# A change to a kernel

A Trainium2 kernel in raw Bass. Each change is traced through the code before it is run; then its result is given, and at the end why.

## The inputs

From the reference program:

~~~python
D_MODEL = 1024
BATCH = 1
SEQ = 1024
DEPTH = 1
N_MIXERS = 2
N_ATTN_LAYERS = (DEPTH + N_MIXERS - 1) // N_MIXERS
N_CONV_LAYERS = DEPTH // N_MIXERS
HEAD_DIM = 64
N_Q_HEADS = D_MODEL // HEAD_DIM
N_KV_HEADS = 4
GQA_GROUP = N_Q_HEADS // N_KV_HEADS
WINDOW = 128
Q_DIM = N_Q_HEADS * HEAD_DIM
KV_DIM = N_KV_HEADS * HEAD_DIM
QKV_DIM = Q_DIM + 2 * KV_DIM
NUM_BUCKETS = 32
MAX_EXACT = NUM_BUCKETS // 2
MAX_DISTANCE = 128
CONV_CHANNELS = D_MODEL
CONV_WIDTH = 31
N_EXPERTS = 32
TOP_K = 4
D_EXPERT = D_MODEL
SWIGLU_LIMIT = 7.0
SWIGLU_ALPHA = 1.702
EXPERT_BLOCK = 128
NORM_EPS = 1e-5
NEG_INF = -1e30
kernel_name = "hybrid_swa_conformer_moe_adaln"
_drawn_inputs = setup_inputs
def setup_inputs(seed: int = 0) -> dict:
    key = jax.random.key(seed)
    ks = jax.random.split(key, 32)
    D, E, F = D_MODEL, N_EXPERTS, D_EXPERT
    nrm = lambda k, shape, s: jax.random.normal(k, shape, jnp.float32) * s
    return {
        "x": nrm(ks[0], (BATCH, SEQ, D), 1.0),
        "c": nrm(ks[1], (BATCH, D), 1.0),
        "w_mod": nrm(ks[2], (DEPTH, D, 6 * D), 0.5 * D ** -0.5),
        "b_mod": nrm(ks[3], (DEPTH, 6 * D), 0.02),
        "norm_mix_g": 1.0 + nrm(ks[4], (DEPTH, D), 0.02),
        "norm_ffn_g": 1.0 + nrm(ks[5], (DEPTH, D), 0.02),
        "attn_w_qkv": nrm(ks[6], (N_ATTN_LAYERS, D, QKV_DIM), D ** -0.5),
        "attn_b_qkv": nrm(ks[7], (N_ATTN_LAYERS, QKV_DIM), 0.02),
        "attn_w_o": nrm(ks[8], (N_ATTN_LAYERS, Q_DIM, D), Q_DIM ** -0.5),
        "attn_b_o": nrm(ks[9], (N_ATTN_LAYERS, D), 0.02),
        "attn_sinks": nrm(ks[10], (N_ATTN_LAYERS, N_Q_HEADS), 0.5),
        "rel_bias_table": nrm(ks[11], (NUM_BUCKETS, N_Q_HEADS), 0.5),
        "conv_w_in": nrm(ks[12], (N_CONV_LAYERS, D, 2 * CONV_CHANNELS), D ** -0.5),
        "conv_b_in": nrm(ks[13], (N_CONV_LAYERS, 2 * CONV_CHANNELS), 0.02),
        "conv_w_dw": nrm(ks[14], (N_CONV_LAYERS, CONV_WIDTH, CONV_CHANNELS), CONV_WIDTH ** -0.5),
        "conv_b_dw": nrm(ks[15], (N_CONV_LAYERS, CONV_CHANNELS), 0.02),
        "conv_ln_g": 1.0 + nrm(ks[16], (N_CONV_LAYERS, CONV_CHANNELS), 0.02),
        "conv_ln_b": nrm(ks[17], (N_CONV_LAYERS, CONV_CHANNELS), 0.02),
        "conv_w_out": nrm(ks[18], (N_CONV_LAYERS, CONV_CHANNELS, D), CONV_CHANNELS ** -0.5),
        "conv_b_out": nrm(ks[19], (N_CONV_LAYERS, D), 0.02),
        "router_w": nrm(ks[20], (DEPTH, D, E), D ** -0.5),
        "router_b": nrm(ks[21], (DEPTH, E), 0.01),
        "moe_w_in": nrm(ks[22], (DEPTH, E, D, 2 * F), D ** -0.5),
        "moe_b_in": nrm(ks[23], (DEPTH, E, 2 * F), 0.02),
        "moe_w_out": nrm(ks[24], (DEPTH, E, F, D), F ** -0.5),
        "moe_b_out": nrm(ks[25], (DEPTH, E, D), 0.02),
        "final_norm_g": 1.0 + nrm(ks[26], (D,), 0.02),
    }
def setup_inputs(seed=0):
    import zlib
    import numpy as np
    out = dict(_drawn_inputs(seed))
    spreads = {}
    factors = {'norm_mix_g': 8.0,
     'norm_ffn_g': 3.404,
     'attn_b_qkv': 6.055,
     'attn_b_o': 5.728,
     'attn_sinks': 59.876,
     'router_b': 21.902,
     'moe_b_in': 8.0,
     'moe_b_out': 41.676,
     'final_norm_g': 7.717}
    for name, (base, spread) in spreads.items():
        noise = np.random.default_rng([zlib.crc32(name.encode()), seed]).standard_normal(out[name].shape)
        drawn = base * np.exp(spread * noise) if base else spread * noise
        out[name] = __import__('jax').numpy.asarray(drawn.astype(out[name].dtype))
    for name, factor in factors.items():
        out[name] = (out[name] * factor).astype(out[name].dtype)
    return out
~~~

## The kernel

This version passes the check below. Parts that the changes do not touch are left out, as marked.

~~~python
import numpy as np
import concourse.bass as bass
from concourse import mybir
from contextlib import ExitStack
P = 128
D = 1024
SEQ = 1024
KT = D // P
TT = SEQ // P
HD = 64
NQ, NKV, GRP = 16, 4, 4
QKV = 1536
NBUCKET = 32
E = 32
# ... lines 15 to 18 left out
UNITS = TT * NKV
# ... lines 20 to 27 left out
PIECE = 4096
NPIECE = 6
NRUN = 4
# ... lines 31 to 34 left out
V_BMOD, V_GMIX, V_GFFN, V_BQKV, V_BO, V_N = 0, 48, 56, 64, 76, 84
# ... lines 36 to 41 left out
    return sum(wide_count if wide(q) else narrow_count for q in range(r))
def turns(r):
    return [(a, 2 if P + 32 * a < WIDTHS[r] else 1, q) for a in range(P // 32) if 32 * a < WIDTHS[r] for q in range(P // 32)]
def program(nc, x, c, w_mod, vecs, w_qkv, w_o, sinks, rel_table, router_w, router_b,
# ... lines 46 to 51 left out
    AX = mybir.AxisListType
    ctx = ExitStack()
    with ctx:
        def sb(name, shape, dt=f32):
            return ctx.enter_context(nc.sbuf_tensor(name, shape, dt))
        def sem(name):
            return ctx.enter_context(nc.semaphore(name))
# ... lines 59 to 64 left out
        ring = sb("ring", [P, NPIECE * PIECE])
        xr = sb("xr", [P, TT, D])
# ... lines 67 to 74 left out
        late = 2 * PIECE
# ... lines 76 to 102 left out
        xn2 = U[:, 0:2048].rearrange("p (b n) -> p b n", b=2)
        h2T = U[:, 2048:4096].rearrange("p (b k n) -> p b k n", b=2, k=KT)
# ... lines 105 to 154 left out
        yg = ring[:, 0:NYG * TOPK * D].rearrange("p (b j n) -> p b j n", b=NYG, j=TOPK)
        outb = ring[:, 16384:18432].rearrange("p (b n) -> p b n", b=2)
        junk3 = ring[:, 18432:19456]
        ident = sb("ident", [P, P])
        ones = sb("ones", [P, P])
# ... lines 160 to 164 left out
        modT = sb("modT", [P, 48])
# ... lines 166 to 169 left out
        Af = sb("Af", [P, KT])
# ... lines 171 to 179 left out
        rstd = sb("rstd", [P, 3 * TT + 2])
# ... lines 181 to 183 left out
        row_w, row_base, row_iota, row_rank = slots[:, 0:E], slots[:, E:2 * E], slots[:, 2 * E:4 * E], slots[:, 4 * E:5 * E]
        experts = vecr[0:1, 0:E].bitcast(i32)
# ... lines 186 to 191 stand in the diff
        e_i = U[:, 15744:15744 + E].bitcast(i32)
        e_f = sb("e_f", [P, E])
# ... lines 194 to 200 left out
        lg = sb("lg", [P, E])
# ... lines 202 to 210 left out
        ps = ctx.enter_context(nc.psum_tensor("ps", [P, 8 * 512], f32))
        def bank(b, n=1):
# ... lines 213 to 219 stand in the diff
        s_v = sem("dve_chain"); s_a = sem("act_chain")
        s_pl = sem("place_row_ready"); s_cs = sem("sigmoid_c"); s_ca = sem("silu_c")
# ... lines 222 to 233 left out
        s_rec = sem("denominators_ready"); s_gt = sem("gated_ready"); s_dg = sem("diag_ready"); s_bc = sem("broadcast_product"); s_gB = sem("gates_broadcast"); s_xb = sem("x_plus_bias")
        s_op = sem("o_product"); s_x1 = sem("x1_ready"); s_sq2 = sem("squares2_done"); s_rstd2 = sem("rstd2_ready"); s_xn2 = sem("xn2_ready")
        s_xnd = [sem(f"xn_stored{b}") for b in range(2)]; s_x2 = sem("xn2_transposed"); s_h2a = sem("h2T_ready")
# ... lines 237 to 245 left out
        s_wl = [sem(f"piece_loaded{p}") for p in range(NPIECE)]
# ... lines 247 to 277 left out
            else:
                eng.wait_ge(s_qa, by_act.index(n) + 1)
# ... lines 280 to 307 stand in the diff
            return bank(1) if n == len(o_parts) - 1 else bank(7 - 2 * (n % 2))
        def q_bank(n):
# ... lines 310 to 312 left out
        def load_piece(eng, e, p, done):
            eng.dma_start(piece(p).rearrange("p (q n) -> p q n", q=NRUN),
                          moe_w[bass.ds(e, 1), p].rearrange("o q p n -> (o p) q n")).then_inc(done, 16)
        def load_runs(eng, e, p, first, end, done):
            eng.dma_start(piece(p).rearrange("p (q n) -> p q n", q=NRUN)[:, first:end, :],
                          moe_w[bass.ds(e, 1), p, first:end].rearrange("o q p n -> (o p) q n")).then_inc(done, 16)
# ... lines 319 to 331 left out
        def _(sp):
# ... lines 333 to 341 left out
            def load_x(t):
                sp.dma_start(xr[:, t, :], x[t * P:(t + 1) * P, :]).then_inc(s_x[t], 16)
# ... lines 344 to 365 left out
            sp.dma_start(bias_rows_d, rowsR.rearrange("h (o n) -> h o n", o=1).to_broadcast([NQ, P, RROW])).then_inc(s_Rd, 16)
# ... lines 367 to 378 left out
            def store_normed(t):
                sp.wait_ge(s_xn2, t + 1)
                sp.dma_start(xn_d[t * P:(t + 1) * P, :], xn2[:, t % 2, :]).then_inc(s_xnd[t % 2], 16)
            def store_x1(t):
                sp.wait_ge(s_x1, parts_to[t])
                sp.dma_start(acc_d[t * P:(t + 1) * P, :], xr[:, t, :]).then_inc(s_x1d, 16)
            sp.wait_ge(s_x1, parts_to[0])
            for b in range(2):
                sp.dma_start(acc_d[SEQ + b * P:SEQ + (b + 1) * P, :], xr[:, 0, :]).then_inc(s_x1d, 16)
            for t in range(TT - 2):
                store_x1(t)
                store_normed(t)
            sp.wait_ge(s_pv, UNITS)
            sp.wait_ge(s_sadd, UNITS)
            mb_v = moe_b.rearrange("(e i v) p -> v e i p", e=E, v=4)
            for v in range(4):
                sp.dma_start(mb4[v * E:(v + 1) * E, :].rearrange("e (i p) -> e i p", p=P), mb_v[v]).then_inc(s_mb, 16)
# ... lines 396 to 403 stand in the diff
                e = sp.value_load(experts[:, r:r + 1], min_val=0, max_val=E - 1)
                for p in range(NPIECE):
                    if r:
# ... lines 407 to 417 stand in the diff
            for t in range(TT):
                sp.dma_start(xr[:, t, :], acc_d[t * P:(t + 1) * P, :]).then_inc(s_x[t], 16)
            for t in range(TT):
                sp.wait_ge(s_ob, t + 1)
                sp.dma_start(out[t * P:(t + 1) * P, :], xr[:, t, :]).then_inc(s_st[t % 2], 16)
# ... lines 423 to 427 left out
            with sp.If(n_more >= 1):
# ... lines 429 to 436 left out
                for t in range(TT):
                    sp.dma_start(xr[:, t, :], acc_d[t * P:(t + 1) * P, :]).then_inc(s_x[t], 16)
# ... lines 439 to 444 left out
        def _(pool):
            pc = [0]
            def link(ins):
                pc[0] += 1
                ins.then_inc(s_p, 1)
                pool.wait_ge(s_p, pc[0])
            pool.memset(mhalf[:, :], -0.5)
            pool.memset(ones[:, :], 1.0)
            pool.memset(cpad, 0.0)
            link(pool.memset(ident[:, :], 0.0))
            pool.iota(places_i, pattern=[[1, IDS]], base=0, channel_multiplier=0)
            pool.affine_select(out=ident[:, :], in_=ident[:, :], compare_op=ALU.not_equal, fill=1.0,
                               base=0, pattern=[[-1, P]], channel_multiplier=1)
            pool.affine_select(out=tri[:, :], in_=ones[:, :], compare_op=ALU.is_gt, fill=0.0,
# ... lines 459 to 462 left out
            def rstd_of(first, n):
                link(pool.tensor_scalar(var[:, first:first + n], ss[:, first:first + n], 1.0 / D, EPS, ALU.mult, ALU.add))
                return pool.tensor_tensor(out=rstd[:, first:first + n], in0=var[:, first:first + n],
                                          in1=mhalf[:, 0:n], op=ALU.pow)
            for t in range(TT):
# ... lines 468 to 470 left out
                pool.tensor_scalar(scale_x[:, t, :], ident[:, :], rstd[:, t:t + 1], None, ALU.mult).then_inc(s_xn, 1)
            pool.wait_ge(s_gB, 1)
            for t in range(TT):
                pool.tensor_tensor(out=xr[:, t, :], in0=xr[:, t, :], in1=gboB, op=ALU.add).then_inc(s_xb, 1)
            for n in range(TT):
                pool.wait_ge(s_sq2, n + 1)
                rstd_of(TT + n, 1).then_inc(s_rstd2, 1)
            for b in range(2):
                pool.wait_ge(s_xnd[b], TT // 2 * 16)
# ... lines 480 to 551 left out
            with pool.If(n_more >= 1):
# ... lines 553 to 566 left out
                with pool.Fori(0, NOVER) as i:
                    with pool.If(i < n_more):
# ... lines 569 to 575 left out
                        pool.indirect_dma_start(out=xg[:, 0, :], out_offset=None, in_=xn_d,
                                                in_offset=bass.IndirectOffsetOnAxis(ap=idx_o, axis=0)).then_inc(s_og, 16)
# ... lines 578 to 590 left out
        def _(act):
            ac = [0]
            def link(ins):
                ac[0] += 1
                ins.then_inc(s_a, 1)
                act.wait_ge(s_a, ac[0])
            act.dma_start(table[:, :], rel_table).then_inc(s_small, 16)
            act.dma_start(bucketR, bucket_rows).then_inc(s_small, 16)
            act.dma_start(fillR, window_fill).then_inc(s_small, 16)
# ... lines 600 to 602 left out
            act.activation(vecT[:, :], bank(6)[:, 0:V_N], ACT.Copy).then_inc(s_vecT, 1)
            def squares(t):
# ... lines 605 to 607 left out
                act.activation(junk1, xr[:, t, :], ACT.Square, accum_out=ss[:, t:t + 1]).then_inc(s_sq, 1)
# ... lines 609 to 622 left out
            act.dma_start(bvB[:, :], vecs.rearrange("r n -> (r n)")[(V_BQKV + 10) * P:(V_BQKV + 12) * P]
                           .partition_broadcast(P)).then_inc(s_bv, 16)
            act.dma_start(sinkB[:, :], sinks.partition_broadcast(P)).then_inc(s_bv, 16)
# ... lines 626 to 628 left out
            def exps(u):
                act.wait_ge(s_nm, u + 1)
                for r in range(GRP):
                    act.activation(scores[:, u % 2, r, P:], scores[:, u % 2, r, P:], ACT.Exp,
                                   bias=negm[:, u % 2, r:r + 1], accum_out=rs[:, u % 2, r:r + 1])
                act.activation(es[:, u % 2, :], dsk[:, u % 2, :], ACT.Exp).then_inc(s_exp, 1)
            def normalise(u):
                act.wait_ge(s_rec, u + 1)
                for r in range(GRP):
                    last = act.activation(scores[:, u % 2, r, P:], scores[:, u % 2, r, P:], ACT.Copy,
                                          scale=rec[:, u % 2, r:r + 1])
                last.then_inc(s_nrm, 1)
            for n in by_act:
                kind, m, h = groups[n]
                act.wait_ge(s_qkv, n + 1)
                if kind == "k":
                    for z in range(2):
                        part = slice(64 * z, 64 * z + 64)
                        last = act.activation(kT[part, 2 * m + z, h * 512:h * 512 + 512], group_bank(n)[part, :], ACT.Identity,
                                              bias=vecT[part, V_BQKV + 8 + m:V_BQKV + 9 + m])
                else:
                    if m == 0:
                        act.wait_ge(s_msum, NMOD)
                    last = act.activation(qT[:, 0, m, :], group_bank(n), ACT.Identity, scale=0.125, bias=bq8[:, m:m + 1])
# ... lines 653 to 659 left out
                elif n == 1:
                    for t in range(5, TT):
                        tile_evacuate(t)
            def attn_evacuate(u):
                b, g = u // NKV, u % NKV
                act.wait_ge(s_pv, u + 1)
                act.activation(attnT[:, 2 * g:2 * g + 2, b * P:(b + 1) * P],
                               bank(6)[:, 0:256].rearrange("p (m n) -> p m n", m=2), ACT.Copy).then_inc(s_at, 1)
            def squares2(t):
                act.wait_ge(s_x1, parts_to[t])
                if t:
                    act.wait_ge(s_sq2, t)
                act.activation(junk2, xr[:, t, :], ACT.Square, accum_out=ss[:, TT + t:TT + t + 1]).then_inc(s_sq2, 1)
            def h2_evacuate(t, h):
# ... lines 674 to 683 stand in the diff
                    act.dma_start(wr[:, :, :], router_w.rearrange("(k p) n -> p k n", p=P)).then_inc(s_router, 16)
                if 1 <= u < UNITS:
# ... lines 686 to 692 stand in the diff
                if u - 1 in q_late:
                    m, z = q_late[u - 1]
                    act.wait_ge(s_qkv, len(groups) + u)
                    act.activation(qT[:, 1, m, z * 256:z * 256 + 256], q_bank(u - 1)[:, 0:256], ACT.Identity, scale=0.125,
                                   bias=bq8[:, m:m + 1])\
# ... lines 698 to 703 stand in the diff
                act.wait_ge(s_xtp, q + 1)
                n = WIDTHS[0]
                for k in (2 * q, 2 * q + 1):
                    at = k % 2 * 256
                    last = act.activation(xT[:, k, 0:n], bank(first_bank[q])[:, at:at + n], ACT.Identity,
                                          scale=Af[:, k:k + 1], bias=modT[:, 24 + k:25 + k])
                last.then_inc(s_xT, 1)
            def rows_scale(r, first, end):
                act.wait_ge(s_xv, r)
                for k in range(first, end):
# ... lines 714 to 718 left out
                    last = act.activation(columns_of(r)[:, k, 0:WIDTHS[r]], rows, ACT.Identity, scale=Af[:, k:k + 1],
                                          bias=modT[:, 24 + k:25 + k])
                if end == KT:
                    last.then_inc(s_xT, 1)
            def final_squares(t):
                act.wait_ge(s_x[t], 32)
                if t:
                    act.wait_ge(s_sq3, t)
                act.activation(junk5, xr[:, t, :], ACT.Square, accum_out=ss[:, 16 + t:17 + t]).then_inc(s_sq3, 1)
            def slot(r):
                n = WIDTHS[r]
                for j in range(8):
                    act.wait_ge(s_gr, r * 8 + j + 1)
                    act.activation(sbuf_[:, j % 2, 0:n], gbuf[:, j % 2, 0:n], ACT.Sigmoid, scale=1.702)\
                        .then_inc(s_sg, 1)
                    if r == E - 1 and j >= 4:
                        final_squares(j - 4)
                    if r % 2 and r + 1 < E:
# ... lines 737 to 748 stand in the diff
            act.wait_ge(s_lg, TT)
            for q in range(0, FIRST_ROUNDS, 2):
# ... lines 751 to 756 left out
            for h in range(2):
                half = slice(h * 512, h * 512 + 512)
                act.wait_ge(s_ye, gathers[LAST_SLOT] + h + 1)
                act.activation(junk5[0:n, half], ysb[0:n, 0, half], ACT.Square, scale=D ** -0.5,
# ... lines 761 to 763 left out
            with act.If(n_more >= 1):
                with act.Fori(0, NOVER) as i:
                    with act.If(i < n_more):
                        act.wait_ge(s_ox, i * 1 + 1)
                        for k in range(KT):
                            last = act.activation(xT[:, k, 0:P], bank(4 + k // 4)[:, k % 4 * P:(k % 4 + 1) * P], ACT.Identity,
                                                  scale=Af[:, k:k + 1], bias=modT[:, 24 + k:25 + k])
                        last.then_inc(s_oxT, 1)
                        for j in range(8):
                            act.wait_ge(s_ogr, i * 8 + j + 1)
                            act.activation(sbuf_[:, j % 2, 0:P], gbuf[:, j % 2, 0:P], ACT.Sigmoid, scale=1.702).then_inc(s_osg, 1)
                        for m in range(8):
                            act.wait_ge(s_omm, i * 16 + 8 + m + 1)
                            act.activation(yT[:, m, 0:P], bank(m % 4)[:, 0:P], ACT.Identity, scale=modT[:, 40 + m:41 + m],
                                           bias=bias_now[:, 16 + m:17 + m]).then_inc(s_ome, 1)
                for t in range(TT):
# ... lines 780 to 782 left out
                    act.activation(junk3, xr[:, t, :], ACT.Square, accum_out=ss[:, 16 + t:17 + t]).then_inc(s_sq3, 1)
        @block.vector
        def _(dve):
            vc = [0]
            def link(ins):
                vc[0] += 1
                ins.then_inc(s_v, 1)
                dve.wait_ge(s_v, vc[0])
# ... lines 791 to 805 left out
            dve.wait_ge(s_small, 48)
# ... lines 807 to 851 left out
            dve.wait_ge(s_bv, 32)
# ... lines 853 to 870 left out
            link(dve.tensor_tensor(out=gbo[:, :], in0=modT[:, 16:24], in1=vecT[:, V_BO:V_BO + 8], op=ALU.mult))
            dve.wait_ge(s_qkv, by_dve[-1] + 1)
            for n in range(2 * KT):
                k = n % KT
                col = modT[:, 16 + k:17 + k] if n < KT else gbo[:, k:k + 1]
                dve.tensor_scalar(diag[:, n, :], ident[:, :], col, None, ALU.mult).then_inc(s_dg, 1)
            link(dve.tensor_tensor(out=key_mask[:, 0, :], in0=tri[:, :], in1=ident[:, :], op=ALU.add))
# ... lines 878 to 883 left out
            def scores_in(u):
# ... lines 885 to 896 left out
                link(dve.tensor_reduce(out=mx[:, u % 2, :], in_=wrapped, axis=AX.X, op=ALU.max))
# ... lines 898 to 901 left out
            def probs_out(u):
# ... lines 903 to 906 left out
                for v in range(2 if u // NKV else 1):
                    last = dve.tensor_tensor(out=probsT[:, u % 2, v, :].rearrange("p (h n) -> p h n", h=GRP), in0=src,
                                             in1=key_mask[:, v:v + 1, :].to_broadcast([P, GRP, P]), op=ALU.mult)
# ... lines 910 to 914 left out
            def o_gate(n):
                _, t, lo, hi = o_parts[n]
                dve.wait_ge(s_op, n + 1)
                if n:
                    dve.wait_ge(s_x1, n)
                dve.tensor_tensor(out=gated[:, 0:hi - lo], in0=o_bank(n)[:, 0:hi - lo], in1=gmB[:, lo:hi], op=ALU.mult).then_inc(s_gt, 1)
            def residual(n):
                _, t, lo, hi = o_parts[n]
                dve.wait_ge(s_gt, n + 1)
                dve.wait_ge(s_xb, t + 1)
                dve.tensor_tensor(out=xr[:, t, lo:hi], in0=xr[:, t, lo:hi], in1=gated[:, 0:hi - lo], op=ALU.add).then_inc(s_x1, 1)
# ... lines 926 to 940 stand in the diff
                link(dve.tensor_copy(here, idx8[:, 0:TOPK]))
                link(dve.tensor_tensor(out=onehot,
                                       in0=here.rearrange("p (j o) -> p j o", o=1).to_broadcast([P, TOPK, E]),
                                       in1=e_f[:, :].rearrange("p (o e) -> p o e", o=1).to_broadcast([P, TOPK, E]),
                                       op=ALU.is_equal))
                dve.tensor_reduce(out=mask[:, t % 2, :], in_=onehot.rearrange("p j e -> p e j"), axis=AX.X,
                                  op=ALU.add).then_inc(s_mask, 1)
            def count(t):
# ... lines 949 to 952 left out
                    dve.tensor_copy(macc[:, 0, :], mask[:, 0, :]).then_inc(s_macc, 1)
                dve.wait_ge(s_macc, t + 1)
# ... lines 955 to 967 stand in the diff
                link(dve.tensor_tensor(out=ohp[:, :, :], in0=onehot,
                                       in1=choice_bank(t)[:, 0:E].rearrange("p (o e) -> p o e", o=1).to_broadcast([P, TOPK, E]),
                                       op=ALU.mult))
                link(dve.tensor_reduce(out=here, in_=ohp[:, :, :], axis=AX.X, op=ALU.add))
# ... lines 972 to 974 left out
            def add_list(t):
                dve.wait_ge(s_list, t + 1)
                src = bank(3)[:, 288:288 + IDS]
                if t:
                    ins = dve.tensor_tensor(out=ids_f, in0=src, in1=ids_f, op=ALU.add)
                else:
                    ins = dve.tensor_copy(ids_f, src)
                ins.then_inc(s_idf, 1)
                dve.wait_ge(s_idf, t + 1)
            scores_in(0)
            for u in range(STEPS):
                if 1 <= u <= UNITS and u - 1 not in waits_late:
                    probs_out(u - 1)
                if u < UNITS and u - 1 not in waits_late:
                    denominators(u)
                if u + 1 < UNITS:
                    scores_in(u + 1)
                if u - 1 in o_at:
                    o_gate(o_at[u - 1])
                    residual(o_at[u - 1])
                if u in place_at:
                    places(place_at[u])
                if u in waits_late:
# ... lines 998 to 1019 stand in the diff
            link(dve.tensor_scalar(keycol4, bank(2)[:, 288:289], float(E), p_e[:, 0:1], ALU.mult, ALU.subtract))
            link(dve.scalar_tensor_tensor(out=junk4, in0=keyrow, scalar=keycol4, in1=ones[:, 0:E], op0=ALU.is_gt, op1=ALU.mult,
# ... lines 1022 to 1024 left out
            add_list(TT - 1)
# ... lines 1026 to 1031 left out
            dve.tensor_tensor(out=perm_diag, in0=perm4.rearrange("p (o e) -> p o e", o=1).to_broadcast([P, 4, E]),
                              in1=in_group.rearrange("p (v o) -> p v o", o=1).to_broadcast([P, 4, E]), op=ALU.mult).then_inc(s_perm, 1)
            link(dve.tensor_tensor(out=gates[:, :, :], in0=top8[:, :, 0:TOPK],
                                   in1=top8[:, :, 0:1].to_broadcast([P, TT, TOPK]), op=ALU.subtract))
# ... lines 1036 to 1059 left out
            link(dve.tensor_tensor(out=biasT[:, 16:24, :], in0=bsrc[:, 16:24, :],
                                   in1=modT[:, 40:48].rearrange("p (n o) -> p n o", o=1).to_broadcast([P, 8, E]), op=ALU.mult))
# ... lines 1062 to 1070 left out
            dve.tensor_scalar(dg[:, 1, :], ident[0:E, 0:E], thrcol, None, ALU.mult)
            dve.tensor_scalar(dg[:, 2, :], ident[0:E, 0:E], ovrcol, None, ALU.mult).then_inc(s_plt, 1)
# ... lines 1073 to 1258 left out
        def _(pe):
            pe.wait_ge(s_const, 1)
            pe.wait_ge(s_vec, 16)
            pe.transpose(bank(6)[:, 0:V_N], vecr[:, :], ident[0:V_N, 0:V_N]).then_inc(s_vT, 1)
# ... lines 1263 to 1302 left out
            pe.wait_ge(s_small, 48)
# ... lines 1304 to 1330 left out
            for n, (kind, m, h) in enumerate(groups):
# ... lines 1332 to 1352 left out
                for piece_n in mod_after.get(n, ()):
                    mod_products(piece_n)
                for b in gates_after.get(n, ()):
                    pe.wait_ge(s_modT, NMOD)
                    pe.wait_ge(s_dg, b + 1)
                    pe.matmul(bank(4, 4)[:, b * P:(b + 1) * P], ones[:, :], diag[:, b, :], start=True, stop=True)\
# ... lines 1359 to 1362 left out
            def probs_transpose(u):
# ... lines 1364 to 1366 left out
                for place in range(GRP):
                    last = pe.transpose(bank(4)[:, place * P:(place + 1) * P], scores[:, u % 2, place, P:], ident[:, :])
# ... lines 1369 to 1383 left out
            def o_product(n):
                _, t, lo, hi = o_parts[n]
                if t == 0:
                    pe.wait_ge(s_wo[lo // 512], 16)
                pe.wait_ge(s_at, 4 * t + 4)
# ... lines 1389 to 1395 stand in the diff
                    last = pe.matmul(o_bank(n)[:, 0:hi - lo], attnT[:, k, t * P:(t + 1) * P], wo[:, k, lo:hi],
                                     start=(k == 0), stop=(k == KT - 1))
                last.then_inc(s_op, 1)
            def q_product(m, z):
                if m or z:
                    pe.wait_ge(s_qa, len(by_act) + 2 * m + z - 1)
                for k in range(KT):
                    last = pe.matmul(q_bank(2 * m + z)[:, 0:256], wq[:, k, m * P:(m + 1) * P], hT[:, k, 512 + z * 256:768 + z * 256],
# ... lines 1404 to 1427 stand in the diff
                last.then_inc(s_lg, 1)
            def ranks(t):
                pe.wait_ge(s_mask, t + 1)
                last = pe.matmul(choice_bank(t)[:, 0:E], tri[:, :], mask[:, t % 2, :], start=True, stop=(t == 0))
                if t:
                    last = pe.matmul(choice_bank(t)[:, 0:E], ones[:, :], macc[:, t - 1, :], start=False, stop=True)
# ... lines 1434 to 1438 left out
                                     start=True, stop=True)
                last.then_inc(s_list, 1)
# ... lines 1441 to 1448 stand in the diff
                if 1 <= u <= UNITS:
                    pv_product(u - 1)
                if u + 2 < UNITS:
                    scores_product(u + 2)
                if u in q_late:
                    q_product(*q_late[u])
                if u in o_at:
# ... lines 1456 to 1472 stand in the diff
            for j in range(TOPK):
                last = pe.matmul(bank(2)[j * E:(j + 1) * E, 288:289], macc[:, TT - 1, :], ones[:, 0:1], start=True, stop=True)
            last.then_inc(s_cnt, 1)
            keep_busy(1)
# ... lines 1477 to 1482 left out
            keep_busy(1)
# ... lines 1484 to 1489 left out
            keep_busy(1)
            pe.wait_ge(s_plt, 1)
            pe.matmul(bank(3)[0:E, 160:161], tri[0:E, 0:E], nbcol, start=True, stop=True)
            pe.matmul(bank(3)[0:1, 161:162], nbcol, ones[0:E, 0:1], start=True, stop=True).then_inc(s_plp, 1)
            keep_busy(2)
            pe.wait_ge(s_plt, 2)
            pe.matmul(bank(3)[:, 192:288], ones[0:E, :], dg.rearrange("p v e -> p (v e)"), start=True, stop=True).then_inc(s_plp, 1)
            pe.wait_ge(s_plt, 3)
            pe.matmul(bank(2)[0:1, 0:64], slotcol, member, start=True, stop=True)
            pe.matmul(bank(2)[0:1, 64:128], ones[0:E, 0:1], places_o, start=True, stop=True).then_inc(s_plp, 1)
            def first_rows_transpose():
                for b, rows in blocks(0):
# ... lines 1502 to 1505 left out
                    for q in range(4):
                        for k in (2 * q, 2 * q + 1):
                            last = pe.transpose(bank(first_bank[q])[:, k % 2 * 256 + b * P:k % 2 * 256 + b * P + P],
                                                xg[:, b, k * P:(k + 1) * P], ident[:, :])
                        if b:
                            last.then_inc(s_xtp, 1)
            def last_rows_back(h):
                r, n = LAST_SLOT, WIDTHS[LAST_SLOT]
                pe.wait_ge(s_me, r * 8 + 4 * h + 4)
                for m in range(4 * h, 4 * h + 4):
                    last = pe.transpose(bank(h)[0:n, (m % 4) * P:(m % 4 + 1) * P], yT[:, m, 0:n], ident[:, :])
                last.then_inc(s_ytp, 1)
            def slot(r):
# ... lines 1519 to 1527 left out
                for j in range(8):
                    if r == 0 and j == 0:
                        pe.wait_ge(s_wl[0], 16)
                    elif j % 2 == 0:
                        pe.wait_ge(s_wl[j // 2], loads_of(r, j // 2))
                    if r or j >= 4:
# ... lines 1534 to 1540 stand in the diff
                def down_product(m, k):
                    w = piece(4 + m // 4).rearrange("p (k n) -> p k n", k=KT)
                    for lo, hi in parts:
# ... lines 1544 to 1546 left out
                pe.wait_ge(s_wl[4], loads_of(r, 4))
# ... lines 1548 to 1560 left out
                pe.wait_ge(s_wl[5], loads_of(r, 5))
# ... lines 1562 to 1568 left out
            keep_busy(1)
# ... lines 1570 to 1576 left out
            with pe.If(n_more >= 1):
                pe.wait_ge(s_lst, 32)
                pe.sem_inc(s_ofree, 1)
                with pe.Fori(0, NOVER) as i:
                    with pe.If(i < n_more):
                        pe.wait_ge(s_og, i * 16 + 16)
                        for k in range(KT):
                            last = pe.transpose(bank(4 + k // 4)[:, k % 4 * P:(k % 4 + 1) * P], xg[:, 0, k * P:(k + 1) * P],
                                                ident[:, :])
# ... lines 1586 to 1630 left out
def kernel(x, c, w_mod, b_mod, norm_mix_g, norm_ffn_g, attn_w_qkv, attn_b_qkv, attn_w_o, attn_b_o,
# ... lines 1632 to 1639 left out
    ins = {
# ... lines 1641 to 1646 left out
        "moe_b": np.concatenate([np.asarray(moe_b_in)[0].reshape(E, 16, P), np.asarray(moe_b_out)[0].reshape(E, 8, P)],
                                axis=1).reshape(E * 24, P),
# ... lines 1649 to 1662 left out
~~~

## The check

Each version is built for the chip and then run in the instruction-level simulator with its race detector on. The run must end, and the outputs must be finite and agree with the reference within bounds. A version can fail by a data race, a semaphore race, a deadlock, NaN or inf, wrong values, a read of memory that it has not written, or a refusal by the build. The simulator fills memory that was never written with NaN and refuses most reads of bytes that still belong to an earlier tile.

## Change 1, to the kernel above

~~~diff
--- before.py
+++ after.py
@@ -186,6 +186,8 @@
         n_over = vecr[0:1, E:E + 1].bitcast(i32)
         brB = sb("brB", [P, E])
         wr = sb("wr", [P, KT, E])
+        wr_shift = sb("wr_shift", [P, E])
+        wr_parts = ring[:, late + 2304:late + 2560].rearrange("p (k e) -> p k e", k=KT)
         places_i = U[:, 15488:15488 + IDS].bitcast(i32)
         zeros_o = xg[:, 0, 0:256].bitcast(u32)
         tok_i = sb("tok_i", [P, TT], i32)
@@ -213,7 +215,7 @@
             return ps[:, 512 * b:512 * (b + n)]
         s_c = sem("c_loaded"); s_vec = sem("vecs_loaded")
         s_x = [sem(f"x_loaded{t}") for t in range(TT)]
-        s_small = sem("bias_inputs_loaded"); s_bv = sem("v_bias_and_sinks_loaded"); s_router = sem("router_loaded")
+        s_small = sem("bias_inputs_loaded"); s_bv = sem("v_bias_and_sinks_loaded"); s_router = sem("router_loaded"); s_wr = sem("router_scaled")
         s_mod = [sem(f"mod_piece_loaded{b}") for b in range(4)]
         s_msum = sem("mod_summed"); s_modmm = sem("mod_product"); s_modT = sem("modT_ready")
         s_wkv = sem("wkv_loaded"); s_wq = sem("wq_loaded"); s_const = sem("constants_ready"); s_p = sem("pool_chain")
@@ -280,28 +282,31 @@
         def o_start(t):
             return max(2 * KT + 2 * t, 4 * (t + 1) + 1)
         q_late = {n: (n // 2, n % 2) for n in range(2 * KT)}
+        LAST = TT - 1
         o_parts = []
         for t in range(TT):
             o_parts.append((o_start(t), t, 0, 512))
-            if t + 1 < TT and o_start(t + 1) > o_start(t) + 2:
+            if t == LAST or o_start(t + 1) > o_start(t) + 2:
                 o_parts += [(o_start(t) + 1, t, 512, 768), (o_start(t) + 2, t, 768, D)]
             else:
                 o_parts.append((o_start(t) + 1, t, 512, D))
         o_at = {part[0]: n for n, part in enumerate(o_parts)}
         parts_to = [sum(part[1] <= t for part in o_parts) for t in range(TT)]
         normed = {o_start(t) + 3: t for t in range(TT)}
-        x2_half = {o_start(t) + 4 + h: (t, h) for t in range(TT) for h in range(2) if (t, h) != (TT - 1, 1)}
-        logit_at = {o_start(t) + 6: t for t in range(TT - 1)}
-        choose_at = {o_start(t) + 7: t for t in range(TT)}
-        rank_at = {o_start(t) + 7: t for t in range(TT)}
-        place_at = {o_start(t) + 8: t for t in range(TT)}
-        STEPS = o_start(TT - 1) + 10
-        waits_late = {u for u in range(1, UNITS) if u in choose_at or u in place_at or u in normed}
+        norm_at = {o_start(t) + 4: t for t in range(LAST)}
+        x2_half = {o_start(t) + 2 + (t == LAST - 2) + h: (t, h) for t in range(LAST) for h in range(2)}
+        x2_half[o_start(LAST) + 1], x2_half[o_start(LAST) + 3] = (LAST, 0), (LAST, 1)
+        logit_step = [o_start(t) + (5 if t < LAST - 1 else 4 if t < LAST else 3) for t in range(TT)]
+        logit_at = {logit_step[t]: t for t in range(TT)}
+        choose_at = {logit_step[t] + 1: t for t in range(TT)}
+        rank_at = {logit_step[t] + 1: t for t in range(TT)}
+        place_at = {logit_step[t] + 2: t for t in range(TT)}
+        STEPS = logit_step[LAST] + 3
+        waits_late = {u for u in range(1, UNITS) if u in choose_at or u in place_at or u in norm_at}
         def lists_before(t):
-            return sum(u < o_start(t) + 6 for u in place_at)
+            return sum(u < logit_step[t] for u in place_at)
         def ranks_before(t):
-            return sum(u < o_start(t) + 6 for u in rank_at)
-        LAST = TT - 1
+            return sum(u < logit_step[t] for u in rank_at)
         def choice_bank(t):
             return bank(0) if t == LAST else bank(3)
         def o_bank(n):
@@ -396,8 +401,8 @@
             sp.dma_start(fgB, final_g.partition_broadcast(P)).then_inc(s_late, 16)
             sp.dma_start(slots, slot_table.partition_broadcast(P)).then_inc(s_late, 16)
             store_normed(TT - 2)
+            store_x1(TT - 2)
             store_normed(TT - 1)
-            store_x1(TT - 2)
             store_x1(TT - 1)
             sp.wait_ge(s_row, 1)
             for r in range(E):
@@ -407,11 +412,11 @@
                         spread = wide(r) and not wide(r - 1)
                         sp.wait_ge(s_mm, (r - 1) * 16 + (steps_spread if spread else steps_to)[p])
                     if r == 0 and p == 0:
-                        load_runs(sp, e, 0, 0, 3, s_wl[0])
+                        load_runs(sp, e, 0, 0, 1, s_wl[0])
+                        sp.wait_ge(s_wl[0], 16)
                         sp.wait_ge(s_g0, 16)
+                        load_runs(sp, e, 0, 1, NRUN, s_wl[0])
                         sp.wait_ge(s_g, gathers[1] * 16 - 16)
-                        sp.wait_ge(s_wl[0], 16)
-                        load_runs(sp, e, 0, 3, NRUN, s_wl[0])
                     else:
                         load_piece(sp, e, p, s_wl[p])
             sp.wait_ge(s_sout, gathers[E - 1] * 16)
@@ -674,10 +679,7 @@
                 act.wait_ge(s_x2, 2 * t + h + 1)
                 if t >= 2 and h == 0:
                     act.wait_ge(s_lg, t - 1)
-                for k in range(4 * h, 4 * h + 4):
-                    last = act.activation(h2T[:, t % 2, k, :], bank(2)[:, (k % 4) * P:(k % 4 + 1) * P], ACT.Identity,
-                                          scale=Af[:, k:k + 1], bias=modT[:, 24 + k:25 + k])
-                last.then_inc(s_h2a, 1)
+                act.activation(h2T[:, t % 2, 4 * h:4 * h + 4, :].rearrange("p k n -> p (k n)"), bank(2), ACT.Copy).then_inc(s_h2a, 1)
             for u in range(STEPS):
                 if u == 4:
                     act.dma_start(brB[:, :], router_b.partition_broadcast(P)).then_inc(s_router, 16)
@@ -686,7 +688,7 @@
                     normalise(u)
                 if 2 <= u <= UNITS + 1:
                     attn_evacuate(u - 2)
-                if u - 1 in x2_half:
+                if u - 1 in x2_half and x2_half[u - 1] != (LAST, 1):
                     h2_evacuate(*x2_half[u - 1])
                 if u + 1 < UNITS:
                     exps(u + 1)
@@ -698,6 +700,9 @@
                         .then_inc(s_qa, 1)
                 if u in normed:
                     squares2(normed[u])
+            act.wait_ge(s_rstd2, TT)
+            act.wait_ge(s_xnd[LAST % 2], 16 * (LAST // 2))
+            act.activation(xn2[:, LAST % 2, :], xr[:, LAST, :], ACT.Identity, scale=rstd[:, TT + LAST:TT + LAST + 1]).then_inc(s_xn2, 1)
             act.wait_ge(s_lv, 1)
             act.activation(gates[:, :, :], gates[:, :, :], ACT.Exp).then_inc(s_ge, 1)
             def first_rows_evacuate(q):
@@ -737,12 +742,11 @@
                         rows_scale(r + 1, j, j + 1)
                 if r % 2 == 0:
                     rows_scale(r + 1, 0, KT)
-                if r == E - 1:
-                    for t in range(4, TT):
-                        final_squares(t)
                 if r:
                     act.wait_ge(s_yt, r)
                 for m in range(8):
+                    if r == E - 1 and m >= 4:
+                        final_squares(m)
                     act.wait_ge(s_mm, r * 16 + 8 + m + 1)
                     act.activation(yT[:, m, 0:n], bank(4 + m % 4)[:, 0:n], ACT.Identity, scale=modT[:, 40 + m:41 + m],
                                    bias=biasT[:, 16 + m, r:r + 1]).then_inc(s_me, 1)
@@ -926,15 +930,16 @@
             def norm2(t):
                 dve.wait_ge(s_rstd2, t + 1)
                 if t >= 2:
-                    dve.wait_ge(s_x2, 2 * (t - 1))
                     dve.wait_ge(s_xnd[t % 2], 16 * (t // 2))
                 dve.tensor_scalar(xn2[:, t % 2, :], xr[:, t, :], rstd[:, TT + t:TT + t + 1], None, ALU.mult)\
                     .then_inc(s_xn2, 1)
             def choose(t):
                 dve.wait_ge(s_lg, t + 1)
                 if t == 0:
-                    dve.wait_ge(s_router, 32)
-                link(dve.tensor_tensor(out=lg[:, :], in0=choice_bank(t)[:, 0:E], in1=brB[:, :], op=ALU.add))
+                    link(dve.tensor_tensor(out=brB[:, :], in0=bank(3)[:, 64:64 + E], in1=brB[:, :], op=ALU.add))
+                dve.wait_ge(s_rstd2, t + 1)
+                link(dve.scalar_tensor_tensor(out=lg[:, :], in0=choice_bank(t)[:, 0:E], scalar=rstd[:, TT + t:TT + t + 1],
+                                              in1=brB[:, :], op0=ALU.mult, op1=ALU.add))
                 link(dve.max(out=top8[:, t, :], in_=lg[:, :]))
                 link(dve.max_index(out=idx8[:, :], in_max=top8[:, t, :], in_values=lg[:, :]))
                 here = eidx[:, t * TOPK:(t + 1) * TOPK]
@@ -955,13 +960,17 @@
                 if t:
                     dve.wait_ge(s_list, t)
                 link(dve.tensor_scalar(token_of, onehot, token_f[:, t:t + 1], None, ALU.mult))
+            def scale_router():
+                dve.wait_ge(s_router, 32)
+                link(dve.tensor_tensor(out=wr_parts, in0=wr[:, :, :],
+                                       in1=modT[:, 24:32].rearrange("p (k o) -> p k o", o=1).to_broadcast([P, KT, E]), op=ALU.mult))
+                link(dve.tensor_reduce(out=wr_shift[:, :], in_=wr_parts.rearrange("p k e -> p e k"), axis=AX.X, op=ALU.add))
+                dve.tensor_tensor(out=wr[:, :, :], in0=wr[:, :, :],
+                                  in1=Af[:, :].rearrange("p (k o) -> p k o", o=1).to_broadcast([P, KT, E]), op=ALU.mult).then_inc(s_wr, 1)
             def last_half():
                 dve.wait_ge(s_x2, 2 * TT)
                 dve.wait_ge(s_lg, LAST - 1)
-                for k in range(4, 8):
-                    last = dve.tensor_scalar(h2T[:, LAST % 2, k, :], bank(4)[:, (k % 4) * P:(k % 4 + 1) * P],
-                                             Af[:, k:k + 1], modT[:, 24 + k:25 + k], ALU.mult, ALU.add)
-                last.then_inc(s_h2a, 1)
+                dve.tensor_copy(h2T[:, LAST % 2, 4:8, :].rearrange("p k n -> p (k n)"), bank(4)).then_inc(s_h2a, 1)
             def places(t):
                 here = destf[:, t * TOPK:(t + 1) * TOPK]
                 dve.wait_ge(s_rank, t + 1)
@@ -998,22 +1007,19 @@
                     probs_out(u)
                     if u + 1 < UNITS:
                         denominators(u + 1)
-                if u in normed and normed[u] == LAST:
+                if u == logit_step[0] - 1:
+                    scale_router()
+                if u in norm_at:
+                    norm2(norm_at[u])
+                if u - 1 in place_at and place_at[u - 1] < LAST:
+                    add_list(place_at[u - 1])
+                if u in x2_half and x2_half[u] == (LAST, 1):
+                    last_half()
                     link(dve.tensor_scalar(in_group, e_f[:, 0:4], float(E), p_e[:, 0:1], ALU.mult, ALU.add))
                     link(dve.tensor_scalar(in_group, in_group, p_f[:, 0:1], None, ALU.is_equal))
+                if u in choose_at:
                     choose(choose_at[u])
-                if u in normed:
-                    norm2(normed[u])
-                if u in place_at and place_at[u] == LAST - 1:
-                    choose(LAST)
-                if u in place_at and place_at[u] < LAST:
-                    add_list(place_at[u])
-                if u in choose_at:
-                    if choose_at[u] < LAST - 1:
-                        choose(choose_at[u])
                     count(choose_at[u])
-                if u in normed and normed[u] == LAST:
-                    last_half()
             dve.wait_ge(s_cnt, 1)
             cnt_row, cnt_col = bank(2)[:, 256:256 + E], bank(2)[0:E, 288:289]
             dve.scalar_tensor_tensor(out=keyrow, in0=cnt_row, scalar=float(E), in1=e_f[:, :], op0=ALU.mult, op1=ALU.subtract)
@@ -1389,7 +1395,7 @@
                 if n == len(o_parts) - 1:
                     pe.wait_ge(s_sadd, UNITS)
                 elif n >= 2:
-                    pe.wait_ge(s_gt, n if t == LAST else n - 1)
+                    pe.wait_ge(s_gt, n - 1)
                 elif n == 0:
                     pe.wait_ge(s_qa, len(by_act) + 2 * KT)
                 for k in range(KT):
@@ -1404,24 +1410,25 @@
                                      start=(k == 0), stop=(k == KT - 1))
                 last.then_inc(s_qkv, 1)
             def xn2_transpose(t, h):
-                pe.wait_ge(s_xn2, t + 1)
+                pe.wait_ge(s_x1, parts_to[t] if h else o_at[o_start(t)] + 1)
                 if (t or h) and (t, h) != (LAST, 1):
                     pe.wait_ge(s_h2a, 2 * t + h)
                 for k in range(4):
                     last = pe.transpose(bank(4 if (t, h) == (LAST, 1) else 2)[:, k * P:(k + 1) * P],
-                                        xn2[:, t % 2, (4 * h + k) * P:(4 * h + k + 1) * P], ident[:, :])
+                                        xr[:, t, (4 * h + k) * P:(4 * h + k + 1) * P], ident[:, :])
                 last.then_inc(s_x2, 1)
             def logits(t):
-                pe.wait_ge(s_h2a, 2 * t + 2)
-                if t == LAST:
-                    pe.wait_ge(s_xn2, TT)
-                elif lists_before(t):
+                pe.wait_ge(s_h2a, 2 * t + (1 if t == LAST else 2))
+                if t < LAST and lists_before(t):
                     pe.wait_ge(s_idf, lists_before(t))
                 if 0 < t < LAST:
                     pe.wait_ge(s_dest, ranks_before(t))
                 if t == 0:
-                    pe.wait_ge(s_router, 32)
+                    pe.wait_ge(s_wr, 1)
+                    pe.matmul(bank(3)[:, 64:64 + E], ones[:, :], wr_shift[:, :], start=True, stop=True)
                 for k in range(KT):
+                    if t == LAST and k == 4:
+                        pe.wait_ge(s_h2a, 2 * t + 2)
                     for lo, hi in QUERY_HALVES:
                         last = pe.matmul(bank(0 if t == LAST else 3)[lo:hi, 0:E], h2T[:, t % 2, k, lo:hi], wr[:, k, :],
                                          start=(k == 0), stop=(k == KT - 1))
@@ -1441,8 +1448,6 @@
             def keep_busy(n):
                 for _ in range(n):
                     pe.matmul(bank(5), ident[:, :], U[:, 8192:8704], start=True, stop=True)
-            busy_logits = {LAST - 1: 1}
-            busy_ranks = {LAST - 2: 1, LAST - 1: 2, LAST: 2}
             for u in range(STEPS):
                 if u < UNITS:
                     probs_transpose(u)
@@ -1456,17 +1461,13 @@
                     o_product(o_at[u])
                 if u in x2_half:
                     xn2_transpose(*x2_half[u])
-                    if x2_half[u] == (LAST, 0):
-                        xn2_transpose(LAST, 1)
-                        keep_busy(2)
-                        logits(LAST)
                 if u in logit_at:
-                    keep_busy(busy_logits.get(logit_at[u], 0))
                     logits(logit_at[u])
-                if u in place_at and place_at[u] < TT - 1:
+                if u in place_at and place_at[u] < LAST:
                     lists(place_at[u])
                 if u in rank_at:
-                    keep_busy(busy_ranks.get(rank_at[u], 0))
+                    if rank_at[u] == LAST:
+                        keep_busy(1)
                     ranks(rank_at[u])
             pe.wait_ge(s_macc, TT)
             pe.matmul(bank(2)[:, 256:256 + E], ones[:, :], macc[:, TT - 1, :], start=True, stop=True)
@@ -1534,7 +1535,7 @@
                         pe.wait_ge(s_je, r * 8 + j - 3)
                     for s in range(2):
                         for k in range(KT):
-                            if r == 0 and j == 0 and k == 6:
+                            if r == 0 and j == 0 and s == 0 and k == 2:
                                 pe.wait_ge(s_wl[0], 32)
                             last = up_product(j, s, k)
                     last.then_inc(s_mm, 1)
~~~

### Trace

**1. The diff, in order.**
- New SBUF `wr_shift` [P, 32] and view `wr_parts` of `ring`; new semaphore `s_wr`.
- Schedule tables: tile 7 gets three o parts; `norm_at`, `x2_half`, `logit_step`, choose/rank/place steps, `STEPS`, `waits_late` change.
- SP: x1 store of tile 6 moves before normed store of tile 7; piece 0 is split 1+3 runs on `s_wl[0]`.
- ACT: `h2_evacuate` is one Copy of bank 2; the last `xn2` tile is written by ACT; `final_squares(4..7)` moves into the down loop.
- DVE: `norm2` loses its `s_x2` wait; `choose` applies rstd and a folded bias; `scale_router` is new; `last_half` is a copy of bank 4; the loop tail is reordered.
- PE: transposes read `xr`; logits use scaled `wr`, a shift product goes to bank 3 columns 64:96; LAST waits `s_h2a` in two stages; keep_busy calls are removed.
- PE: expert 0's second `s_wl[0]` wait moves to s=0, k=2.

**2. Tables.** `o_start` = 16,18,20,22,24,26,29,33. Parts total 19; tile 7 owns n=16,17,18 at u=33,34,35. `parts_to` = 2,4,6,8,10,13,16,19. `x2_half`: tile 0 at 18,19; tile 5 at 29,30; tile 6 at 31,32; (7,0) at 34; (7,1) at 36. `logit_step` = 21,23,25,27,29,31,33,36. Choose/rank = 22,24,...,32,34,37. Place = 23,25,...,33,35,38. `STEPS` = 39, so place 38 is reached. `norm_at` = 20,22,24,26,28,30,33.

**3. O-product banks.** n=16 takes bank 7, n=17 bank 5, n=18 bank 1. Does the weaker `pe.wait_ge(s_gt, n - 1)` protect them? n=16 waits 15, so gate 14 (bank 7) is done; n=17 waits 16, so gate 15 (bank 5) is done; n=18 waits `s_sadd`. The remaining `keep_busy(1)` at u=37 writes bank 5 after `pe.wait_ge(s_x1, parts_to[t] ...)` = 19 at u=36, past gate 17's read. Closed.

**4. Transposes from `xr`.** (0,0) at u=18 waits `s_x1` ≥ 1, met by DVE step 17. (5,0) waits 11, (6,0) waits 14, (7,0) waits 17, all residuals of the first 512 columns. Half 1 waits `parts_to`. Residual 16 sits at DVE step 34 and needs only `o_product(16)` at PE 33. No cycle.

**5. Algebra.** `wr` becomes w·Af; `wr_shift` sums shift·w over k, and the `ones` matmul sums partitions. `choose` gives rstd·(x·Af·w) + shift·w + bias. The shift lands in bank 3 at 64:96 and the following `start=True` matmuls clear bits, not data, per the Trainium skill's PSUM page. `choose(0)` adds it under a link, and `ranks(0)` waits `s_mask`. The removed `s_router` wait is covered by `scale_router` at DVE step 20. Its first product is linked before `wr` is overwritten. Who held ring columns `late + 2304` before is in omitted lines.

**6. Bank 3 middle trip, t=2.** `lists_before(2)` = 1, `ranks_before(2)` = 2. PE 25 waits `s_idf` ≥ 1 and `s_dest` ≥ 2; DVE runs `add_list(0)` at 24 and `places(1)` at 25. `add_list(0)` precedes `choose(1)`, so `ranks(1)` (mask 2) cannot meet the list read. Last trip, t=6: `s_idf` ≥ 5 from DVE 32, `s_dest` ≥ 6 from `places(5)` at 33. Closed.

**7. h2T reuse.** `h2_evacuate(t,0)` waits `s_lg` ≥ t-1: for t=2 at ACT 23 it needs logits(0) at PE 21; for t=7 at ACT 35 it needs six, PE 31. Half 1 of tile 7 waits the same six in `last_half`. Closed.

**8. xn2.** PE no longer reads it, so only stores matter. Last tile: ACT waits `s_xnd[1]` ≥ 48, the stores of 1, 3, 5. Can ACT's `s_xn2` increment stand in for DVE's seventh? ACT first waits `s_rstd2` ≥ 8, behind `squares2(7)`, which waits `s_x1` ≥ 19; residual 18 at DVE 36 follows `norm2(6)` at DVE 33 in the strict FIFO. The increments are ordered. Closed.

**9. `s_h2a`, two writers.** Fourteen increments cover tiles 0 to 6, all by ACT. The fifteenth and sixteenth come from different engines:
- ACT step 35, `h2_evacuate(7,0)`: `act.activation(h2T[:, t % 2, 4 * h:4 * h + 4, :]..., bank(2), ACT.Copy).then_inc(s_h2a, 1)`
- DVE step 36, `last_half`: `dve.tensor_copy(h2T[:, LAST % 2, 4:8, :]..., bank(4)).then_inc(s_h2a, 1)`

The reader is PE at 36: `pe.wait_ge(s_h2a, 2 * t + (1 if t == LAST else 2))`, that is 15, then k=0..3 read half 0, and at k=4 it waits 16. Can the DVE increment supply the 15? The question is whether something puts ACT's copy before `last_half`.

`last_half` waits `s_x2` ≥ 16. That is PE's (7,1) transpose, whose `s_h2a` wait is excluded by `(t, h) != (LAST, 1)`; it waits only `s_x1` ≥ 19. It goes to bank 4, so it does not need bank 2 drained. `s_lg` ≥ 6 is logits(5), which needs only `s_h2a` ≥ 12. Earlier DVE waits: `o_gate(18)` on `s_op`, residual on `s_gt` and `s_xb`, `add_list(6)` on `s_list` ≥ 7, `choose(6)` on `s_rstd2` ≥ 7 (ACT step 32) and `s_lg` ≥ 7 (`s_h2a` ≥ 14). None reaches ACT step 35. `s_rstd2` ≥ 8, which would imply it, is waited by DVE only in `choose(7)`, after `last_half`.

So if ACT is late, 14 plus the DVE increment makes 15, and PE reads h2T slices 0..3 while ACT has not finished writing them. The old wait on 16 needed both increments; the new 15 can be met by either one.

**10. Remaining places.** `s_wl[0]`: SP waits 16 before issuing runs 1..3, so 16 means run 0 and 32 means all. Three runs earlier matched k=6, so one run matches k=2; the s=1 pass is behind that wait. `final_squares(m)` for m=4..7 follows 0..3, preserving `s_sq3` order, and comes later than before against the same loads. `last_half` and the ACT copy touch different banks, 4 and 2. The PSUM Copy destinations are SBUF, legal for both engines.

**11. Weighing.** Values, banks and progress hold on the printed lines. The one fault is step 9: PE's wait for 15 on `s_h2a` can be met by the ACT or the DVE increment, with no order between them. On usual timing ACT comes first and values would be right, so the expected failure is the detector's report of a semaphore race rather than wrong output; the h2T read race is its consequence.

Verdict before the run: it fails with a semaphore race (chance of passing: 12 in 100).

### Result

The version failed with a semaphore race.

~~~text
SemaphoreRace: DVE (I-6256) increments semaphore 175:h2T_ready from 15 to 16 and is not ordered after PE (I-11684)'s wait for it >= 15, which can be met by Activation (I-3403) (incremented it to 15) and also by this update: on hardware the wait may pass after either.
~~~

## Trying a fix

Step 9 found this fault: I-3403 is ACT's copy in `h2_evacuate(7, 0)`, which raises `s_h2a` to 15; I-6256 is DVE's copy in `last_half`, which takes it from 15 to 16; I-11684 is PE's wait for 15 in `logits(7)`.

~~~diff
--- before.py
+++ after.py
@@ -969,4 +969,5 @@
                                   in1=Af[:, :].rearrange("p (k o) -> p k o", o=1).to_broadcast([P, KT, E]), op=ALU.mult).then_inc(s_wr, 1)
             def last_half():
+                dve.wait_ge(s_h2a, 2 * LAST + 1)
                 dve.wait_ge(s_x2, 2 * TT)
                 dve.wait_ge(s_lg, LAST - 1)
~~~

DVE's increment now follows all fifteen ACT increments, so a count of 15 proves that half 0 is written, and PE keeps its two-stage wait. No cycle arises: the ACT copy needs `s_x2` of 15 and `s_lg` of 6, both reached before `last_half`, and `squares2(7)` comes later on ACT. The remaining risk is a hidden second fault, such as an overlap of `wr_parts` in the ring or the moved `final_squares`, whose surrounding lines are left out. Chance of passing: 84 in 100.

The patched version passed the check.

The pass confirms that, with `last_half` held for 15, DVE's increment follows ACT's and the run ends with values in bounds; the patched version was not run on a chip. The patch cures the fault. It gives up the overlap of ACT's bank 2 copy with DVE's bank 4 copy. Another place is PE's (LAST, 1) transpose: without its exclusion from the `s_h2a` wait it would wait for 15 too.

## Why change 1 failed

An increment that a `wait_ge` did not count is safe if it is ordered after the wait or after the increments that the wait counted; DVE's was ordered after neither, and the message states the hazard as "on hardware the wait may pass after either". Before the change, the wait for 16 needed both increments.

A chip could be harmed: if DVE finished first, the code lets PE read `h2T` slots 0 to 3 before ACT has written them (not run).

The trace in hindsight. The trace's prediction was right, and step 9 decided it. Two side claims are false.
- Step 4, "needs only `o_product(16)`": residual 16 also waits `s_x1` for 16 and `s_xb` for 8, through `o_gate` and `residual`.
- Step 9, "needs only `s_h2a` ≥ 12": `logits(5)` also waits `s_idf` for 4 and `s_dest` for 5. Neither leads to ACT's last copy, so the finding stands.

Step 10's match of one run to `k == 2` infers the piece layout from the old constants, and step 5 left the ring bytes to omitted lines; the patched version's pass supports both in simulation.

To carry over. When one wait on a semaphore is split into a lower and a higher count, check that every increment which the lower wait does not count is ordered after that wait or after the increments that it counts; otherwise order it so or give it a separate semaphore.
